# A change to a kernel

A Trainium2 kernel in Tile. Each change is traced through the code before it is run; then its result is given, and at the end why.

## The inputs

From the reference program:

~~~python
D_MODEL = 1024
BATCH = 1
SEQ = 1024
DEPTH = 1
EPS = 1e-6
Q_BLOCK = 128
H_A = 8
QK_NOPE = 128
QK_ROPE = 64
V_DIM = 128
Q_LORA = 256
KV_LORA = 128
ROPE_THETA = 10000.0
H_B = 16
KV_B = 4
GROUP = H_B // KV_B
HD_B = 64
WINDOW = 128
NUM_BUCKETS = 32
MAX_DISTANCE = 128
D_FF = 2816
CONV_W = 3
W_IN_SIZES = (Q_LORA, KV_LORA + QK_ROPE, H_B * HD_B, KV_B * HD_B, KV_B * HD_B, D_MODEL, D_MODEL)
W_IN_COLS = sum(W_IN_SIZES)
W_IN_SPLITS = tuple(int(s) for s in np.cumsum(W_IN_SIZES)[:-1])
kernel_name = "hybrid_mla_swa_gated_convffn_encoder"
_drawn_inputs = setup_inputs
def setup_inputs(seed: int = 0) -> dict:
    key = jax.random.key(seed)
    ks = jax.random.split(key, 20)
    f32 = jnp.float32
    L = DEPTH
    def nrm(k, shape, scale):
        return jax.random.normal(k, shape, f32) * scale
    def gain(k, shape):
        return 1.0 + 0.05 * jax.random.normal(k, shape, f32)
    return {
        "x": jax.random.normal(ks[0], (BATCH, SEQ, D_MODEL), f32),
        "positions": jnp.arange(SEQ, dtype=jnp.int32),
        "norm1_g": gain(ks[1], (L, D_MODEL)),
        "w_in": nrm(ks[2], (L, D_MODEL, W_IN_COLS), D_MODEL ** -0.5),
        "q_a_norm_g": gain(ks[3], (L, Q_LORA)),
        "w_q_b": nrm(ks[4], (L, Q_LORA, H_A * (QK_NOPE + QK_ROPE)), Q_LORA ** -0.5),
        "kv_a_norm_g": gain(ks[5], (L, KV_LORA)),
        "w_kv_b": nrm(ks[6], (L, KV_LORA, H_A * (QK_NOPE + V_DIM)), KV_LORA ** -0.5),
        "rel_bias": nrm(ks[7], (NUM_BUCKETS, H_B), 0.5),
        "sinks": nrm(ks[8], (L, H_B), 0.5),
        "w_out": nrm(ks[9], (L, D_MODEL, D_MODEL), D_MODEL ** -0.5),
        "norm2_g": gain(ks[10], (L, D_MODEL)),
        "w_up": nrm(ks[11], (L, D_MODEL, 2 * D_FF), D_MODEL ** -0.5),
        "conv_w": nrm(ks[12], (L, CONV_W, 2 * D_FF), CONV_W ** -0.5),
        "conv_b": nrm(ks[13], (L, 2 * D_FF), 0.02),
        "w_down": nrm(ks[14], (L, D_FF, D_MODEL), D_FF ** -0.5),
        "final_norm_g": gain(ks[15], (D_MODEL,)),
    }
def setup_inputs(seed=0):
    import zlib
    import numpy as np
    out = dict(_drawn_inputs(seed))
    spreads = {}
    factors = {'norm1_g': 6.766,
     'q_a_norm_g': 8.0,
     'kv_a_norm_g': 8.0,
     'sinks': 8.0,
     'conv_b': 22.712,
     'norm2_g': 8.0}
    for name, (base, spread) in spreads.items():
        noise = np.random.default_rng([zlib.crc32(name.encode()), seed]).standard_normal(out[name].shape)
        drawn = base * np.exp(spread * noise) if base else spread * noise
        out[name] = __import__('jax').numpy.asarray(drawn.astype(out[name].dtype))
    for name, factor in factors.items():
        out[name] = (out[name] * factor).astype(out[name].dtype)
    return out
~~~

## The kernel

This version passes the check below. Parts that the changes do not touch are left out, as marked.

~~~python
import math
from contextlib import ExitStack
import numpy as np
import concourse.bass as bass
import concourse.tile as tile
from concourse import mybir
from concourse._compat import with_exitstack
from concourse.masks import make_identity
F32 = mybir.dt.float32
BF16 = mybir.dt.bfloat16
F32R = mybir.dt.float32r
I32 = mybir.dt.int32
# ... lines 13 to 15 left out
PSUM = bass.MemoryType.PSUM
P = 128
S = 1024
D = 1024
NT = S // P
KD = D // P
EPS = 1e-6
H_A = 8
NOPE = 128
ROPE = 64
# ... lines 26 to 29 left out
KV_B = 4
HD_B = 64
WINDOW = 128
D_FF = 2816
NF = D_FF // P
SPAN = P + 2 * WINDOW
HQ = P // 2
BAND = HQ + 2 * WINDOW
LAT = Q_LORA + KV_LORA + ROPE
C_Q = LAT
C_K = C_Q + H_B * HD_B
C_V = C_K + KV_B * HD_B
C_GA = C_V + KV_B * HD_B
C_GB = C_GA + D
TW = 512
MASKED = -1e30
INV_2PI = 1.0 / (2.0 * math.pi)
C1 = 3217.0 / 512.0
C2 = float(np.round((2.0 * math.pi - C1) * 2.0**27) / 2.0**27)
C3 = float(np.float32(2.0 * math.pi - C1 - C2))
# ... lines 50 to 64 stand in the diff
    return ap.bitcast(F32)
@with_exitstack
def encoder_layer(ctx, tc, x, positions, norm1_g, w_in, q_a_norm_g, w_q_b, kv_a_norm_g, w_kv_b,
                  rel_bias, sinks, w_out, norm2_g, w_up, conv_w, conv_b, w_down, final_norm_g,
                  onehot, freq, out):
    nc = tc.nc
    x, w_in, w_q_b, w_kv_b = x[0], w_in[0], w_q_b[0], w_kv_b[0]
    w_out, w_up, conv_w, w_down, out = w_out[0], w_up[0], conv_w[0], w_down[0], out[0]
    cp = ctx.enter_context(tc.tile_pool(name="cp", bufs=1))
    wp = ctx.enter_context(tc.tile_pool(name="wp", bufs=1))
    dp = ctx.enter_context(tc.tile_pool(name="dp", bufs=1, space=bass.MemoryType.DRAM))
    ga_d = [dp.tile([P, S], F32, name=f"ga_d{t}") for t in range(KD)]
    mb_d = [dp.tile([P, S], F32, name=f"mb_d{t}") for t in range(KD)]
    mx_d = [dp.tile([P, 4, 2, KD, P], F32, name=f"mx_d{j}") for j in range(2)]
    mx_l = dp.tile([P, 4, 2, P], F32, name="mx_l")
# ... lines 80 to 87 left out
    def weights(src, a, b, pool=None):
        raw = wp.tile([P, a, b], F32, tag="raw", bufs=2, name="raw")
        nc.sync.dma_start(raw, src)
        n = 4 if pool is None else 1
        hi = (pool or wp).tile([P, a, b], F32R, tag="whi", bufs=n, name="whi")
        lo = (pool or wp).tile([P, a, b], F32R, tag="wlo", bufs=n, name="wlo")
        nc.scalar.copy(hi, raw)
        for i in range(0, a, a // 2):
            q = slice(i, i + a // 2)
            nc.gpsimd.tensor_tensor(lo[:, q], raw[:, q], f32(hi[:, q]), op=ALU.subtract)
        return hi, lo
    def weights4(src, a, b, c):
        raw = wp.tile([P, a, b, c], F32, tag="raw", bufs=2, name="raw")
        for i in range(a):
            nc.sync.dma_start(raw[:, i], src[:, i])
        hi = wp.tile([P, a, b, c], F32R, tag="whi", bufs=4, name="whi")
        lo = wp.tile([P, a, b, c], F32R, tag="wlo", bufs=4, name="wlo")
        nc.scalar.copy(hi, raw)
        for i in range(a):
            nc.gpsimd.tensor_tensor(lo[:, i], raw[:, i], f32(hi[:, i]), op=ALU.subtract)
        return hi, lo
    def columns(w, c0, n, pool=None):
        k = w.shape[0] // P
        return weights(w[:, c0:c0 + n].rearrange("(k p) c -> p k c", p=P), k, n, pool)
    def split(hi, lo, src):
        nc.scalar.copy(hi, src)
        nc.vector.tensor_tensor(lo, src, f32(hi), op=ALU.subtract)
    def three(ps, terms):
        n = len(terms)
        for i, (a, b) in enumerate(terms):
            nc.tensor.matmul(ps, a, b, start=(i == 0), stop=(i == n - 1))
    ident = cp.tile([P, P], F32, name="ident")
    make_identity(nc, ident)
# ... lines 121 to 124 left out
    def rstd_of(pool, sumsq, n, tag="rstd"):
        r = pool.tile([P, 1], F32, tag=tag, bufs=4, name="rstd")
        nc.scalar.activation(r, sumsq, AF.Sqrt, bias=epst, scale=1.0 / n)
# ... lines 128 to 130 left out
    def row(pool, src, n, name):
        t = pool.tile([P, n], F32, name=name)
        nc.sync.dma_start(t, bass.AP(src.tensor, src.offset, [[0, P], [1, n]]))
# ... lines 134 to 143 left out
    def rope(dst, src, cs, sn, t1, t2):
        for lo_, sign in ((0, -1.0), (hr, 1.0)):
            a, b = src[..., lo_:lo_ + hr], src[..., hr - lo_:ROPE - lo_]
            nc.vector.tensor_tensor(t1[..., lo_:lo_ + hr], a, cs, op=ALU.mult)
            nc.vector.scalar_tensor_tensor(t2[..., lo_:lo_ + hr], b, sign, sn, op0=ALU.mult, op1=ALU.mult)
        nc.vector.tensor_tensor(dst, t1, t2, op=ALU.add)
    c0 = ExitStack()
    hp = c0.enter_context(tc.tile_pool(name="hp", bufs=1, side="right"))
# ... lines 152 to 154 left out
    for j in range(2):
        ht_h.append(big([P, KD, 512], f"ht_h{j}"))
        ht_l.append(big([P, KD, 512], f"ht_l{j}"))
    with ExitStack() as p0:
        rp = p0.enter_context(tc.tile_pool(name="rp", bufs=1))
        ps = p0.enter_context(tc.tile_pool(name="ps0", bufs=1, space=PSUM))
# ... lines 161 to 163 left out
        def load_x(i):
            xts.append(rp.tile([P, D], F32, tag="xt", bufs=4, name="xt"))
            nc.sync.dma_start(xts[i], x[i * P:(i + 1) * P, :])
        def load_wl(j):
            raw = rp.tile([P, 2, LAT], F32, tag="wraw", bufs=4, padded_shape=[P, 2, 512], name="wlraw")
            nc.sync.dma_start(raw, w_in[2 * P * j:2 * P * (j + 1), :LAT].rearrange("(k p) c -> p k c", p=P))
            hi = rp.tile([P, 2, LAT], F32R, name=f"wlhi{j}")
            lo = rp.tile([P, 2, LAT], F32R, name=f"wllo{j}")
            wl.append((hi, lo, raw))
        def wl_hi(j, eng):
            hi, _, raw = wl[j]
            if eng is nc.scalar:
                eng.copy(hi, raw)
            else:
                eng.tensor_copy(hi, raw)
        def wl_lo(j, eng):
            hi, lo, raw = wl[j]
            eng.tensor_tensor(lo, raw, f32(hi), op=ALU.subtract)
        warm = ps.tile([P, 512], F32, tag="pj", bufs=4, name="warm")
        for _ in range(WARM):
            nc.tensor.matmul(warm[:, :P], ident, ident, start=True, stop=True)
# ... lines 185 to 187 left out
        nc.sync.dma_start(n1row, bass.AP(norm1_g.tensor, norm1_g.offset, [[0, P], [1, D]]))
# ... lines 189 to 196 left out
        def scaled(i):
# ... lines 198 to 201 left out
            nc.scalar.activation(junk, xts[i], AF.Square, accum_out=ss)
            rs[i] = rstd_of(cp, ss, D)
        def normed(i):
            xt = xts[i]
            for c in range(2 if i == 0 else 1):
                c = slice(c * 512, (c + 1) * 512) if i == 0 else slice(0, D)
                nc.vector.scalar_tensor_tensor(xt[:, c], xt[:, c], rs[i], n1row[:, c], op0=ALU.mult, op1=ALU.mult)
            pt = pts[i] = ps.tile([P, KD, P], F32, tag="pt", bufs=2, name="pt")
            for k in range(KD):
                nc.tensor.transpose(pt[:, k, :], xt[:, k * P:(k + 1) * P], ident)
        def parted(i):
            hf, tok = i // 4, slice(i % 4 * P, (i % 4 + 1) * P)
            split(ht_h[hf][:, :, tok], ht_l[hf][:, :, tok], pts.pop(i))
        pjs = {}
        def latents(i, ks=range(KD)):
            if i not in pjs:
                pjs[i] = ps.tile([P, 512], F32, tag="pj", bufs=4, name="pj")
            tok = slice(i % 4 * P, (i % 4 + 1) * P)
            for k in ks:
                wh, wlo = wl[k // 2][0][:, k % 2, :], wl[k // 2][1][:, k % 2, :]
                th, tl = ht_h[i // 4][:, k, tok], ht_l[i // 4][:, k, tok]
                for j, (a, b) in enumerate(((th, wh), (th, wlo), (tl, wh))):
# ... lines 224 to 246 left out
        tp = ps.tile([P, 512], F32, tag="pj", bufs=4, name="tp")
# ... lines 248 to 251 left out
        for t in range(KD):
            if t < KD:
                tb_d[t] = dp.tile([2, HQ, TW], F32, name=f"tb_d{t}")
                nc.sync.dma_start(tb_d[t], tc_d[2 * t:2 * t + 2, None, :].broadcast_to([2, HQ, TW]))
        srow = row(rp, sinks, H_B, "srow")
        for j in range(2):
            rows = slice(j * HQ, (j + 1) * HQ)
            nc.vector.tensor_scalar(nsink[rows], srow[rows].rearrange("p (t j) -> p t j", j=2)[:, :, j], -1.0, None,
                                    op0=ALU.mult)
# ... lines 261 to 265 left out
        def absorb_load():
            for src in (wq_v[:, 0, :, :NOPE], wq_v[:, 1, :, :NOPE], kv_w[:, :, :NOPE]):
                raw = rp.tile([P, H_A, NOPE], F32, tag="wraw", bufs=4, name="wqn")
                nc.sync.dma_start(raw, src)
                wqn.append(raw)
        def absorb_turn(h):
            pw = ps.tile([P, 4, P], F32, tag="pj", bufs=4, name="pw")
            for k in range(3):
                nc.tensor.transpose(pw[:, k, :], wqn[k][:, h, :], ident)
            wt = wts[h] = rp.tile([P, 3, P], F32, tag="wt", bufs=2, name="wt")
            nc.scalar.copy(wt, pw[:, :3])
        def absorb(h):
            wt = wts.pop(h)
            pm = ps.tile([P, 4, P], F32, tag="pj", bufs=4, name="pm")
# ... lines 280 to 284 left out
        def rope_tables():
            pos_i = rp.tile([P, NT], I32, tag="wt", bufs=2, padded_shape=[P, 3 * P], name="pos_i")
# ... lines 287 to 290 left out
            nc.sync.dma_start(frow, bass.AP(freq.tensor, freq.offset, [[0, P], [1, hr]]))
            shape = [P, NT, hr]
            ang = rp.tile(shape, F32, name="ang")
            nc.vector.tensor_tensor(ang, pos_f[:, :, None].broadcast_to(shape),
                                    frow[:, None, :].broadcast_to(shape), op=ALU.mult)
            kk = rp.tile(shape, F32, name="kk")
            nc.vector.tensor_scalar(kk, ang, INV_2PI, MAGIC, op0=ALU.mult, op1=ALU.add)
            nc.vector.tensor_scalar(kk, kk, MAGIC, None, op0=ALU.subtract)
            kh_ = rp.tile(shape, F32, name="kh_")
            nc.vector.tensor_scalar(kh_, kk, 1.0 / 4096.0, MAGIC, op0=ALU.mult, op1=ALU.add)
            nc.vector.tensor_scalar(kh_, kh_, MAGIC, 4096.0, op0=ALU.subtract, op1=ALU.mult)
            nc.vector.tensor_tensor(kk, kk, kh_, op=ALU.subtract)
            for c in (C1, C2, C3):
                for part in (kh_, kk):
                    nc.vector.scalar_tensor_tensor(ang, part, -c, ang, op0=ALU.mult, op1=ALU.add)
            nc.vector.tensor_scalar(ang, ang, PI_IN, -PI_IN, op0=ALU.min, op1=ALU.max)
            ab = rp.tile(shape, F32, name="ab")
            nc.vector.scalar_tensor_tensor(ab, ang, -1.0, ang, op0=ALU.mult, op1=ALU.max)
            nc.scalar.activation(sinv, ang, AF.Sin)
            nc.scalar.activation(cosv, ab, AF.Sin, bias=half_pi, scale=-1.0)
        def tile_step(i):
# ... lines 312 to 324 left out
            if i == TAB:
# ... lines 326 to 328 left out
            pj = pjs.pop(i)
# ... lines 330 to 332 left out
            nc.scalar.activation(jq, pj[:, :Q_LORA], AF.Square, accum_out=sq)
            nc.scalar.activation(jq[:, :KV_LORA], pj[:, Q_LORA:c_kr], AF.Square, accum_out=sk)
# ... lines 335 to 337 left out
            nc.vector.scalar_tensor_tensor(lat[:, :Q_LORA], pj[:, :Q_LORA], rq, qg, op0=ALU.mult, op1=ALU.mult)
            nc.vector.scalar_tensor_tensor(lat[:, Q_LORA:], pj[:, Q_LORA:c_kr], rk, kg, op0=ALU.mult, op1=ALU.mult)
            nc.vector.tensor_copy(kr[:, i, :], pj[:, c_kr:LAT])
            (nc.gpsimd if i == NT - 1 else nc.sync).dma_start(lat_d[i], lat)
            if i >= NT - 2:
                j = slice(0, 4) if i == NT - 2 else slice(4, NT)
                kt1, kt2 = [rp.tile([P, 4, ROPE], F32, tag="jq", bufs=2, name="kt") for _ in range(2)]
# ... lines 345 to 354 left out
        ptc = ps.tile([P, 512], F32, tag="pj", bufs=4, name="ptc")
        for j in range(4):
            nc.tensor.transpose(ptc[:, j * 2 * NF:(j + 1) * 2 * NF], cwr[:, j], ident[:2 * NF, :2 * NF])
# ... lines 358 to 364 left out
    def absorb_into(u, pair, pj):
        qs[u] = pair
        h, hf = u % H_A, u // H_A
        tok = slice(hf * 512, (hf + 1) * 512)
        terms = []
        for k in range(2):
            wh, wlo = [w[:, k, h % 4] for w in wqk[u // 4]]
            terms += [(wh, lt["h"][:, k, tok]), (wh, lt["l"][:, k, tok]), (wlo, lt["h"][:, k, tok])]
        three(pj, terms)
        split(pair[0], pair[1], pj)
    with ExitStack() as pa:
        ap_ = pa.enter_context(tc.tile_pool(name="ap_", bufs=1, reuse_waits="tile"))
        ps = pa.enter_context(tc.tile_pool(name="psA", bufs=1, space=PSUM, reuse_waits="tile"))
        def project(w, hf, post):
            hi, lo = w()
            pj = ps.tile([P, 512], F32, tag="pj", bufs=3, name="pj")
            tok = slice(hf * 512, (hf + 1) * 512)
            for k in range(KD):
                for j, (a, b) in enumerate(((hi, ht_h[hf]), (hi, ht_l[hf]), (lo, ht_h[hf]))):
# ... lines 384 to 388 left out
        def once(c0):
            got = []
            def w():
                if not got:
                    got.append(columns(w_in, c0, P))
# ... lines 394 to 396 left out
        def keys(g):
            w = once(C_K + g * HD_B)
            def post(pj, tok):
                if tok.start == 0:
                    for gg in (g, g + 1):
                        kws[gg] = [ap_.tile([P, S], F32R, tag="kw", bufs=4, name="kw") for _ in range(2)]
                for j in range(2):
                    kh, kl = kws[g + j]
                    a = slice(j * HD_B, (j + 1) * HD_B)
                    b = slice((1 - j) * HD_B, (2 - j) * HD_B)
# ... lines 407 to 412 left out
        def queries(t):
            w = once(C_Q + t * P)
            def post(pj, tok):
                hf = tok.start // 512
                qss[t, hf] = ap_.tile([P, 512 // HQ, 2, HQ], F32R, tag="qs", bufs=4, name="qs")
                for j in range(2):
                    q_ = qss[t, hf][:, :, j]
                    a = slice(j * HD_B, (j + 1) * HD_B)
                    b = slice((1 - j) * HD_B, (2 - j) * HD_B)
                    src = pj[a, :].rearrange("p (m c) -> p m c", c=HQ)
                    nc.scalar.mul(q_[a], src, HD_B ** -0.5)
                    nc.vector.scalar_tensor_tensor(q_[b], src, HD_B ** -0.5, f32(q_[a]),
                                                   op0=ALU.mult, op1=ALU.subtract)
            return [project(w, hf, post) for hf in range(2)]
        gts = {}
        def gates(t, name, c0):
            w = once(c0 + t * P)
            def post(pj, tok):
                hf = tok.start // 512
                g_ = ap_.tile([P, 512], F32, tag="g", bufs=6, name="g")
                gts[t, name, hf] = g_
                nc.vector.tensor_copy(g_, pj)
                if (name, hf) == ("a", 1):
                    for nm_, h_ in (("b", 0), ("b", 1), ("a", 0), ("a", 1)):
                        nc.scalar.activation(gts[t, nm_, h_], gts[t, nm_, h_], AF.Sigmoid)
                    for h_ in range(2):
                        nc.sync.dma_start(ga_d[t][:, h_ * 512:(h_ + 1) * 512], gts.pop((t, "a", h_)))
            return [project(w, hf, post) for hf in range(2)]
        ltiles = []
        def load_lt(n):
            while len(ltiles) < min(n, NT):
                lt_ = ap_.tile([P, c_kr], F32, tag="ob", bufs=3, padded_shape=[P, 512], name="ltile")
                nc.sync.dma_start(lt_, lat_d[len(ltiles)])
                ltiles.append(lt_)
        load_lt(1)
        vw = ap_.tile([P, NT, KV_B, 2 * HD_B], F32R, name="vw")
        def values():
            wv = [columns(w_in[4 * P * j:4 * P * (j + 1)], C_V, KV_B * HD_B) for j in range(2)]
            for i in range(NT):
                tok = slice(i % 4 * P, (i % 4 + 1) * P)
                pj = ps.tile([P, 512], F32, tag="pj", bufs=3, name="pv")
                pv = pj[:, :KV_B * HD_B]
                terms = []
                for k in range(KD):
                    wh, wlo = wv[k // 4][0][:, k % 4, :], wv[k // 4][1][:, k % 4, :]
                    th, tl = ht_h[i // 4][:, k, tok], ht_l[i // 4][:, k, tok]
                    terms += [(th, wh), (th, wlo), (tl, wh)]
                three(pv, terms)
                split(vw[:, i, :, :HD_B], vw[:, i, :, HD_B:], pv.rearrange("p (g d) -> p g d", d=HD_B))
                yield
        def rotated():
            wr = weights4(wq_v[:, :, :, NOPE:], 2, H_A, ROPE)
            def turn(*srcs):
                pt = ps.tile([P, 512], F32, tag="sc", bufs=2, name="ptq")
                for c, src in enumerate(srcs):
                    nc.tensor.transpose(pt[:, c * P:(c + 1) * P], src, ident)
                return pt.rearrange("p (c t) -> p c t", t=P)
            def turned_q(i, t1):
                pf = turn(*[t1[:, 2 * c:2 * c + 2] for c in range(4)])
                qt_ = ap_.tile([P, H_A, P], F32R, tag="qs", bufs=4, name="qt_")
                for j in range(2):
                    a = slice(j * ROPE, (j + 1) * ROPE)
                    b = slice((1 - j) * ROPE, (2 - j) * ROPE)
                    nc.scalar.copy(qt_[a, j::2], pf[a])
                    nc.vector.tensor_tensor(qt_[b, j::2], pf[a], f32(qt_[a, j::2]), op=ALU.subtract)
                nc.sync.dma_start(qr_d[i // 4][:, :, i % 4 * P:(i % 4 + 1) * P], f32(qt_))
            last = None
            parts = {}
            krr = ap_.tile([P, NT, 2, ROPE], F32, tag="qs", bufs=4, name="krr")
            for j in range(0, NT, 4):
                j = slice(j, j + 4)
                nc.gpsimd.tensor_copy(krr[:, j], kr[:, j, None, :].broadcast_to([P, 4, 2, ROPE]))
            def prep(i):
                tok = slice(i * P, (i + 1) * P)
                load_lt(i + 3)
                pq = turn(*[ltiles[i][:, c * P:(c + 1) * P] for c in range(3)], krr[:, i])
                lh = ap_.tile([P, 4, P], F32R, tag="pth", bufs=2, name="lth")
                ll = ap_.tile([P, 4, P], F32R, tag="ptl", bufs=2, name="ltl")
                split(lh, ll, pq)
                nc.sync.dma_start(lt_d[0][:, :, tok], f32(lh))
                nc.sync.dma_start(lt_d[1][:, :, tok], f32(ll))
                parts[i] = lh, ll
            prep(0)
            for i in range(NT):
                yield
                lh, ll = parts.pop(i)
                pj = ps.tile([P, 512], F32, tag="pj", bufs=3, name="pjr")
                pr = pj.rearrange("p (h c) -> p h c", c=ROPE)
                terms = []
                for k in range(2):
                    terms += [(lh[:, k], wr[0][:, k]), (lh[:, k], wr[1][:, k]), (ll[:, k], wr[0][:, k])]
                three(pr, terms)
                if i + 1 < NT:
                    prep(i + 1)
                if last is not None:
                    turned_q(i - 1, last)
                sh = [P, H_A, ROPE]
                t1 = ap_.tile(sh, F32, tag="g", bufs=6, name="t1")
                t2 = ap_.tile(sh, F32, tag="g", bufs=6, name="t2")
                hsh = [P, H_A, hr]
                rope(t1, pr, cosv[:, i, None, :].broadcast_to(hsh), sinv[:, i, None, :].broadcast_to(hsh), t1, t2)
# ... lines 514 to 517 left out
        def dense_start(j):
            if j == 1:
                for j in range(2):
                    lt[j] = big([P, H_A, 512], f"qr{j}")
                    for c in range(0, H_A, 2):
                        nc.sync.dma_start(f32(lt[j][:, c:c + 2]), qr_d[j][:, c:c + 2])
                return
            for nm_, d_ in (("h", lt_d[0]), ("l", lt_d[1])):
                lt[nm_] = big([P, 4, S], "lt_" + nm_)
                for c in range(4):
                    nc.sync.dma_start(f32(lt[nm_][:, c]), d_[:, c])
            return
            yield
        def absorb_early(u):
            raw = wp.tile([P, 2, 512], F32R, tag="raw", bufs=2, name="qearly")
            absorb_into(u, [raw[:, j] for j in range(2)], ps.tile([P, 512], F32, tag="pj", bufs=3, name="pje"))
            return
            yield
        bts = {}
        obs = {}
        sts = {}
        pts_ = {}
        def around(n):
            lo_k, hi_k = max(n - 1, 0), min(n + 1, NT - 1)
            return lo_k, hi_k - lo_k + 1
        def s1(t, n):
            g = t // 2
            if n == 0:
                bt = bts[t] = ap_.tile([P, BAND], F32, tag="bt", bufs=2, name="bt")
                for j in range(2):
                    nc.sync.dma_start(bt[j * HQ:(j + 1) * HQ],
                                      bass.AP(tb_d[t].tensor, tb_d[t].offset + j * HQ * TW + P - 1,
                                              [[TW - 1, HQ], [1, BAND]]))
            bt = bts[t]
            lo_k, nk = around(n)
            st = sts[t, n] = ap_.tile([P, 2, SPAN + 1], F32, tag="st", bufs=3, name="st")
            nm = cp.tile([P, 2], F32, tag="nm", bufs=4, name="nm")
            sm = cp.tile([P, 2], F32, tag="sm", bufs=4, name="sm")
            spans = []
            for e in range(2):
                q0 = (2 * n + e) * HQ
                k0, k1 = max(q0 - WINDOW, 0), min(q0 + HQ + WINDOW, S)
                spans.append((k0, k1, k0 - lo_k * P, k1 - lo_k * P, k0 - q0 + WINDOW))
            ends = [e * (SPAN + 1) + spans[e][3] for e in range(2)]
            flat = st.rearrange("p e c -> p (e c)")
            nc.gpsimd.tensor_copy(flat[:, ends[0]:ends[1] + 1:ends[1] - ends[0]],
                                  nsink[:, t:t + 1].broadcast_to([P, 2]))
            for e in range(2):
                k0, k1, a, b, c0 = spans[e]
                m = 2 * n + e
                sc = ps.tile([P, 512], F32, tag="sc", bufs=2, name="sc")
                q_ = qss[t, m // 8][:, m % 8].rearrange("p j q -> p (j q)")
                three(sc[:, :k1 - k0], [(q_, kws[g][0][:, k0:k1]), (q_, kws[g][1][:, k0:k1])])
                nc.vector.tensor_tensor_reduce(
                    out=st[:, e, a:b], in0=sc[:, :k1 - k0], in1=bt[:, c0:c0 + k1 - k0], scale=-1.0,
                    scalar=nsink[:, t:t + 1], op0=ALU.add, op1=ALU.min, accum_out=nm[:, e:e + 1])
                nc.scalar.activation(st[:, e, a:b + 1], st[:, e, a:b + 1], AF.Exp, bias=nm[:, e:e + 1],
                                     scale=-1.0, accum_out=sm[:, e:e + 1])
                if a > 0:
                    nc.gpsimd.memset(st[:, e, :a], 0.0)
                if b < nk * P:
                    nc.gpsimd.memset(st[:, e, b:nk * P], 0.0)
            ri = cp.tile([P, 2], F32, tag="ri", bufs=4, name="ri")
            nc.vector.reciprocal(ri, sm)
            if spans[0][3] - spans[0][2] == spans[1][3] - spans[1][2]:
                w = spans[0][3] - spans[0][2]
                step = SPAN + 1 + spans[1][2] - spans[0][2]
                pn = flat[:, spans[0][2]:]
                pn = bass.AP(pn.tensor, pn.offset, [pn.ap[0], [step, 2], [1, w]])
                nc.gpsimd.tensor_tensor(pn, pn, ri[:, :, None].broadcast_to([P, 2, w]), op=ALU.mult)
            else:
                for e in range(2):
                    _, _, a, b, _ = spans[e]
                    nc.gpsimd.tensor_tensor(st[:, e, a:b], st[:, e, a:b], ri[:, e:e + 1].broadcast_to([P, b - a]),
                                            op=ALU.mult)
        def s2(t, n):
            st = sts.pop((t, n))
            _, nk = around(n)
            pt = ps.tile([P, 4, 2, P], F32, tag="pt", bufs=1, name="ptw")
            for c in range(nk):
                for e in range(2):
                    nc.tensor.transpose(pt[:, c, e, :], st[:, e, c * P:(c + 1) * P], ident)
            pth = ap_.tile([P, 3, 2, P], F32R, tag="pth", bufs=2, name="pth")
            ptl = ap_.tile([P, 3, 2, P], F32R, tag="ptl", bufs=2, name="ptl")
            split(pth[:, :nk], ptl[:, :nk], pt[:, :nk])
            pts_[t, n] = pth, ptl
        def s3(t, n):
            pth, ptl = pts_.pop((t, n))
            lo_k, nk = around(n)
            g = t // 2
            hf, nn = n // 4, n % 4
            if nn == 0:
                obs[t, hf] = ap_.tile([P, 512], F32, tag="ob", bufs=3, name="ob")
            ob = obs[t, hf]
            q0 = slice(nn * P, (nn + 1) * P)
            po = ps.tile([P, 512], F32, tag="po", bufs=1, name="po")
            terms = []
            for c in range(nk):
                v = vw[:, lo_k + c, g, :]
                terms += [(v, pth[:, c]), (v, ptl[:, c])]
            pov = po[:, :2 * P].rearrange("p (e j q) -> p e j q", j=2, q=HQ)
            three(po[:, :2 * P], terms)
            t2 = ap_.tile([HD_B, 2, 2, HQ], F32, tag="t2", bufs=2, name="t2")
            nc.scalar.copy(t2, pov[HD_B:])
            for j in range(2):
                nc.vector.tensor_tensor(ob[j * HD_B:(j + 1) * HD_B, q0].rearrange("p (e q) -> p e q", q=HQ),
                                        pov[:HD_B, :, j], t2[:, :, j], op=ALU.add)
            if n == NT - 1:
                for hf in range(2):
                    ob = obs.pop((t, hf))
                    nc.vector.tensor_tensor(ob, ob, gts.pop((t, "b", hf)), op=ALU.mult)
                    nc.sync.dma_start(mb_d[t][:, hf * 512:(hf + 1) * 512], ob)
        def drain(gen):
            for _ in gen:
                pass
        rot = rotated()
        next(rot)
        for _ in values():
            next(rot, None)
        drain(rot)
        for gen in keys(0):
            drain(gen)
        q0_ = queries(0)
        drain(q0_[0])
        s1(0, 0)
        drain(q0_[1])
        def steps():
            for t in range(KD):
                gb, ga = gates(t, "b", C_GB), gates(t, "a", C_GA)
                if t < KD - 1:
                    q_ = queries(t + 1)
                    gens = [gb[0], gb[1], ga[0], q_[0], ga[1], q_[1]]
                    total = 24
                    if t % 4 == 3:
                        gens += keys((t + 1) // 2)
                        total = 32
                else:
                    gens = [gb[0], ga[0], dense_start(0), gb[1], ga[1], dense_start(1)] + [absorb_early(u) for u in range(PRE)]
                    total = END
                chain_ = (None for gen in gens for _ in gen)
                done, pos = 0, 0
                for n in range(NT):
                    for stage in range(3):
                        if stage == 0:
                            if n + 1 < NT:
                                s1(t, n + 1)
                            elif t + 1 < KD:
                                s1(t + 1, 0)
                        elif stage == 1:
                            s2(t, n)
                        elif n > 0:
                            s3(t, n - 1)
                        elif t > 0:
                            s3(t - 1, NT - 1)
                        pos += 1
                        while done < math.ceil(total * pos / 24):
# ... lines 674 to 681 left out
        with tc.manual_schedule(engines={mybir.EngineType.PE}):
            while next(todo) != (KD - 1, MANUAL):
# ... lines 684 to 693 left out
    x2_d = [[dp.tile([P, 512], F32, name=f"x2_d{i}_{cf}") for cf in range(2)] for i in range(NT)]
    tiles = [(0, i) for i in range(NT)] + [(1, i) for i in (6, 7, 2, 3, 0, 4, 1, 5)]
    wos = {0: [], 1: []}
    mparts = {}
    def load_mixed(n):
# ... lines 699 to 701 left out
        t = [cc1.tile([P, KD, P], F32R, tag="mh", bufs=5, name="mh") for _ in range(2)]
# ... lines 703 to 714 left out
    def out_product(n, py, xt):
        cf, i = tiles[n]
        cols = slice(cf * 512, (cf + 1) * 512)
        m = mparts[i]
        terms = []
        for j, (wh, wlo) in wos[cf]:
            for k in range(2):
                mh, ml = m[0][2 * j + k], m[1][2 * j + k]
                terms += [(mh, wh[:, k]), (mh, wlo[:, k]), (ml, wh[:, k])]
        three(py, terms)
        add(nc.vector, xt, py, xt)
        nc.sync.dma_start(x2_d[i][cf], xt)
    with ExitStack() as pb:
        bp = pb.enter_context(tc.tile_pool(name="bp", bufs=1, reuse_waits="tile"))
        ps = pb.enter_context(tc.tile_pool(name="psB", bufs=1, space=PSUM, reuse_waits="tile"))
        lt_h, lt_l = lt["h"], lt["l"]
        scale = 1.0 / math.sqrt(NOPE + ROPE)
        def absorbed(u):
            pair = [bp.tile([P, 512], F32R, tag="q", bufs=4, name="q") for _ in range(2)]
            absorb_into(u, pair, ps.tile([P, 512], F32, tag="pj", bufs=1, name="pjq"))
        pes = {}
        def scores(i):
# ... lines 737 to 739 left out
            q0 = slice(qt * P, (qt + 1) * P)
            sc = ps.tile([P, S], F32, tag="sc", bufs=2, name="sc")
            for kf in range(2):
                kc = slice(kf * 512, (kf + 1) * 512)
                three(sc[:, kc], [(qh[:, q0], lt_h[:, 2, kc]), (qh[:, q0], lt_l[:, 2, kc]), (ql[:, q0], lt_h[:, 2, kc]),
                                  (qr[:, h, q0], lt_h[:, 3, kc]), (qr[:, h, q0], lt_l[:, 3, kc])])
            nm = cp.tile([P, 1], F32, tag="nmb", bufs=4, name="nmb")
            nc.vector.tensor_reduce(nm, sc, axis=AX.X, op=ALU.max, negate=True)
            nms = cp.tile([P, 1], F32, tag="nms", bufs=4, name="nms")
            nc.vector.tensor_scalar(nms, nm, scale, None, op0=ALU.mult)
            sm = cp.tile([P, 1], F32, tag="smb", bufs=4, name="smb")
            pe = pes[i] = bp.tile([P, S], F32, tag="p", bufs=3, name="p")
            nc.scalar.activation(pe, sc, AF.Exp, bias=nms, scale=scale, accum_out=sm)
            ri = cp.tile([P, 1], F32, tag="rib", bufs=4, name="rib")
            nc.vector.reciprocal(ri, sm)
            nc.gpsimd.tensor_tensor(pe, pe, ri.broadcast_to([P, S]), op=ALU.mult)
        pT = {}
        def turned(i):
            u, qt = i // 4, i % 4
            pe = pes.pop(i)
            if qt == 0:
                pT[u] = [[bp.tile([P, 4, 512], F32R, tag="pT", bufs=4, name="pT") for _ in range(2)] for _ in range(2)]
            qq = slice(qt * P, (qt + 1) * P)
            for gk in range(2):
                pt = ps.tile([P, 4, P], F32, tag="pt", bufs=2, name="pt")
                for c in range(4):
                    kcol = (gk * 4 + c) * P
                    nc.tensor.transpose(pt[:, c, :], pe[:, kcol:kcol + P], ident)
                split(pT[u][0][gk][:, :, qq], pT[u][1][gk][:, :, qq], pt)
        ocs = {}
        def weighted(u):
            th, tl = pT.pop(u)
            po = ps.tile([P, 512], F32, tag="po", bufs=1, name="po")
            terms = []
            for gk in range(2):
                for c in range(4):
                    vh, vl = ct[0][:, gk * 4 + c, :], ct[1][:, gk * 4 + c, :]
                    terms += [(vh, th[gk][:, c, :]), (vh, tl[gk][:, c, :]), (vl, th[gk][:, c, :])]
            three(po, terms)
            oh_, ol_ = [bp.tile([P, 512], F32R, tag="oc", bufs=2, name="oc") for _ in range(2)]
            split(oh_, ol_, po)
            ocs[u] = oh_, ol_
        def mixed(u):
            h, hf = u % H_A, u // H_A
            tok = slice(hf * 512, (hf + 1) * 512)
            oh_, ol_ = ocs.pop(u)
            pj = ps.tile([P, 512], F32, tag="pj", bufs=1, name="pjo")
            wh, wlo = wv[0][:, h, :], wv[1][:, h, :]
            three(pj, [(wh, oh_), (wh, ol_), (wlo, oh_)])
            gat = bp.tile([P, 512], F32, tag="gat", bufs=1, name="gat")
            nc.sync.dma_start(gat, ga_d[h][:, tok])
            mbt = bp.tile([P, 512], F32, tag="mbt", bufs=1, name="mbt")
            nc.sync.dma_start(mbt, mb_d[h][:, tok])
            nc.vector.tensor_tensor(gat, pj, gat, op=ALU.mult)
            if u == ni // 4 - 1:
                late_mixed.extend([cc1.tile([P, 512], F32R, tag="tt", bufs=2, name="late") for _ in range(2)])
# ... lines 796 to 804 left out
            for j, src in enumerate((gat, mbt)):
# ... lines 806 to 813 left out
        split(ct[0], ct[1], cv)
        wvr = wp.tile([P, H_A, VD], F32, tag="raw", bufs=2, name="wvr")
# ... lines 816 to 821 left out
        def out_early(n):
            xt = bp.tile([P, 512], F32, tag="q", bufs=4, name="xt")
            nc.sync.dma_start(xt, x[tiles[n][1] * P:(tiles[n][1] + 1) * P, :512])
            out_product(n, ps.tile([P, S], F32, tag="sc", bufs=2, name="pyb")[:, :512], xt)
            load_mixed(n + 2)
        for i in range(ni):
# ... lines 828 to 839 left out
            if i in (ni - 16, ni - 14, ni - 12, ni - 7):
                j = len(wos[0])
                wos[0].append((j, columns(w_out[2 * P * j:2 * P * (j + 1)], 0, 512)))
# ... lines 843 to 845 left out
            if i == ni - 1:
                for j in range(2):
                    wo_raw.append(wp.tile([P, 2, 512], F32, tag="raw", bufs=2, name="wo_raw"))
# ... lines 849 to 856 left out
    hq = c0.enter_context(tc.tile_pool(name="hq", bufs=1, side="right", reuse_waits="tile"))
# ... lines 858 to 877 left out
                a = wp.tile([P, S], F32, tag="raw", bufs=2, name="ra")
                w = wp.tile([P, D], F32, tag="raw", bufs=2, name="rw")
# ... lines 880 to 883 left out
                a = dpool["raw"].tile([P, S], F32, tag="ra", bufs=6, name="ra")
                w = dpool["raw"].tile([P, D], F32, tag="rw", bufs=6, name="rw")
# ... lines 886 to 900 left out
    def preps2(group):
# ... lines 902 to 911 left out
        for phase, pair in todo_:
            if pair not in raws:
                raw_down(pair)
            a0, w0, a1, w1 = raws[pair]
            a11, a21, a12, a22 = a0[:, :512], a0[:, 512:], a1[:, :512], a1[:, 512:]
# ... lines 917 to 948 left out
    def preps(f):
# ... lines 950 to 957 left out
        if f == 0:
            wv_, sp_ = [dpool["xp"].tile([P, KD, P], F32, tag="xt", bufs=3, name="wu") for _ in range(2)]
# ... lines 960 to 984 left out
    gens = [preps(f) for f in range(NF)]
    first = [0, 0, 1] + [0] * 5 + [1] * 6
    todo = (p for g in [(next(gens[f]) for f in first)] + gens[2:] for p in g)
    todo2 = (p for group in groups for p in preps2(group))
    ready = []
    def operand_next():
        p = next(todo, None)
        if p is not None:
            ready.append(p)
# ... lines 994 to 998 left out
        return ready.pop(0)
    bxs, byz = {}, {}
    c3 = ExitStack()
    ps = c3.enter_context(tc.tile_pool(name="psC", bufs=1, space=PSUM, reuse_waits="tile"))
    with ExitStack() as pc:
# ... lines 1004 to 1008 left out
        def second(i, xt, end=False):
            hn = cc.tile([P, D], F32, tag="hn", bufs=2, name="hn")
            ss = cp.tile([P, 1], F32, tag="ss", bufs=4, name="ss2")
            nc.scalar.activation(hn, xt, AF.Square, accum_out=ss)
            r = rstd_of(cp, ss, D)
            nc.vector.scalar_tensor_tensor(hn, xt, r, n2row[0], op0=ALU.mult, op1=ALU.mult)
            pt = ps.tile([P, KD, P], F32, tag="pt", bufs=3, name="pt")
            for k in range(KD):
                nc.tensor.transpose(pt[:, k], hn[:, k * P:(k + 1) * P], ident)
            turns[i] = pt
            q = slice(i % 4 * P, (i % 4 + 1) * P)
            def put(c, src, eng):
                hi, lo = hs[c][:, 0, :, q], hs[c][:, 1, :, q]
                nc.scalar.copy(hi, src)
                sub(eng, lo, src, f32(hi))
# ... lines 1024 to 1026 left out
            if i < 4:
                put(B11, pt[:, :4], nc.vector)
                put(B21, pt[:, 4:], nc.vector)
            elif not end:
                put(B22, pt[:, 4:], nc.vector)
            if (i + 4) % NT not in turns:
                return
            p0, p1 = turns.pop(i % 4), turns.pop(i % 4 + 4)
# ... lines 1035 to 1051 left out
        waiting = []
        xts = {}
        def load_x(n):
# ... lines 1055 to 1058 left out
            cols = slice(cf * 512, (cf + 1) * 512)
            nc.sync.dma_start(xt[:, cols], x[i * P:(i + 1) * P, cols])
        def late_weights():
            wo_late = hq.tile([P, 4, 2, 512], F32, tag="hs", bufs=3, name="wo_late")
            for j in (2, 3):
                wo_raw.append(wo_late[:, j])
                nc.sync.dma_start(wo_raw[j], w_out[2 * P * j:2 * P * (j + 1), 512:].rearrange("(k p) c -> p k c", p=P))
        def rest(n):
# ... lines 1067 to 1073 left out
            if n == NT - 1:
                n2row.append(row(cc, norm2_g, D, "n2row"))
            if n == NT:
                for j in range(4):
                    hi = wp.tile([P, 2, 512], F32R, tag="whi", bufs=4, name="whi")
                    lo = wp.tile([P, 2, 512], F32R, tag="wlo", bufs=4, name="wlo")
                    nc.scalar.copy(hi, wo_raw[j])
                    sub(nc.vector, lo, wo_raw[j], f32(hi))
                    wos[1].append((j, (hi, lo)))
                hs.extend([hq.tile([P, 2, 4, 512], F32R, tag="hs", bufs=3, name=f"hs{j}") for j in range(4, 7)])
            xt = xts.pop(n)
            out_product(n, ps.tile([P, 512], F32, tag="py", bufs=2, name="py"), xt[:, cf * 512:(cf + 1) * 512])
            if cf == 1:
                if waiting:
                    second(*waiting.pop())
                waiting.append((i, xt))
# ... lines 1090 to 1096 left out
        ready += [next(todo) for _ in range(3)]
        second(*waiting.pop(), True)
        for f in (0, 1):
            bxs[f] = ps.tile([P, 512], F32, tag="py", bufs=2, name="bx")
        byz[0] = ps.tile([P, 2, 512], F32, tag="pt", bufs=3, name="byz")
        for bank, j, c in ((bxs[0], 0, B11), (bxs[1], 1, B11), (byz[0][:, 0], 0, B21)):
            product(bank, ready.pop(j), c, True)
        ready += [next(todo) for _ in range(5)]
    c1.close()
    with ExitStack() as pd:
        dd = pd.enter_context(tc.tile_pool(name="dd", bufs=1, reuse_waits="tile"))
        dpool["dd"] = dd
        ready += [next(todo) for _ in range(LEAD - len(ready))]
        def conv(c, f):
# ... lines 1111 to 1114 left out
            nc.scalar.activation(t, c, AF.Identity, bias=cw[:, 3, f:f + 1], scale=cw[:, 1, f:f + 1])
            nc.vector.scalar_tensor_tensor(t[:, 1:], c[:, :S - 1], cw[:, 0, f:f + 1], t[:, 1:],
                                           op0=ALU.mult, op1=ALU.add)
            nc.vector.scalar_tensor_tensor(t[:, :S - 1], c[:, 1:], cw[:, 2, f:f + 1], t[:, :S - 1],
                                           op0=ALU.mult, op1=ALU.add)
# ... lines 1120 to 1124 left out
        T0h, T1h = slice(0, 512), slice(512, S)
        def unit(f):
            if f not in bxs:
                bxs[f] = ps.tile([P, 512], F32, tag="py", bufs=2, name="bx")
                product(bxs[f], operand_next(), B11, True)
            if f not in byz:
                byz[f] = ps.tile([P, 2, 512], F32, tag="pt", bufs=3, name="byz")
                product(byz[f][:, 0], operand_next(), B21, True)
            bx, by, bz = bxs.pop(f), byz[f][:, 0], byz.pop(f)[:, 1]
# ... lines 1134 to 1150 left out
            nc.vector.tensor_tensor(tg, tg, tv, op=ALU.mult)
            if f < NF - 1:
                nc.sync.dma_start(act_d[f], tg)
            else:
                last_act.append(tg)
# ... lines 1156 to 1159 left out
    c0.close()
    with ExitStack() as pe_:
        for name in ("op", "x2", "part", "raw"):
            dpool[name] = pe_.enter_context(tc.tile_pool(name="d_" + name, bufs=1, reuse_waits="tile"))
        ps = pe_.enter_context(tc.tile_pool(name="psE", bufs=1, space=PSUM, reuse_waits="tile"))
        next(todo2)
        x2 = [dpool["x2"].tile([P, D], F32, name=f"x2_{i}") for i in range(NT)]
        for _ in range(2):
# ... lines 1168 to 1174 left out
        halves = (slice(0, 512), slice(512, D))
        def finish_first(i, c):
            y = dpool["raw"].tile([P, D], F32, tag="ra", bufs=6, name="y")
            part, b = [cp.tile([P, 1], F32, tag=t_, bufs=4, name=t_) for t_ in ("ssr", "ssb")]
            nc.scalar.activation(y[:, halves[c]], x2[i][:, halves[c]], AF.Square, accum_out=part)
            nc.vector.tensor_scalar(b, part, 1.0 / D, EPS, op0=ALU.mult, op1=ALU.add)
            nc.gpsimd.tensor_tensor(x2[i][:, halves[c]], x2[i][:, halves[c]], fgrow[:, halves[c]], op=ALU.mult)
            late[i] = y, b
        def finish(i, c):
            y, b = late.pop(i)
            part = cp.tile([P, 1], F32, tag="ss", bufs=4, name="ss5")
            nc.scalar.activation(y[:, halves[c]], x2[i][:, halves[c]], AF.Square, accum_out=part)
            r = cp.tile([P, 1], F32, tag="rstd", bufs=4, name="rstd")
            nc.scalar.activation(r, part, AF.Sqrt, bias=b, scale=1.0 / D)
            r2 = cp.tile([P, 1], F32, tag="rstd2", bufs=4, name="rstd2")
            nc.vector.reciprocal(r2, r)
            nc.vector.scalar_tensor_tensor(y[:, halves[c]], x2[i][:, halves[c]], r2, fgrow[:, halves[c]],
                                           op0=ALU.mult, op1=ALU.mult)
# ... lines 1193 to 1196 left out
        for gi, group in enumerate(groups):
# ... lines 1198 to 1200 left out
            for bank, phase, outs in phases:
                up_ = phase in (0, 1, 3)
                opers = []
                for pair in group:
                    next(todo2, None)
                    opers.append(ready2.pop((phase, pair)))
# ... lines 1207 to 1209 left out
                for j, tp in turns_:
                    if up_ and j == 0:
                        banks[bank, tp] = ps.tile([P, 512], F32, tag=bank, bufs=4, name="b" + bank)
# ... lines 1213 to 1243 left out
def kernel(**inputs):
# ... lines 1245 to 1251 left out
    for name, a in given.items():
        arrays[f"in_{name}_dram"] = a
        args.append(nc.dram_tensor(f"in_{name}_dram", a.shape, mybir.dt.from_np(a.dtype), kind="ExternalInput").ap())
    for i, (shape, dtype) in enumerate(_OUTS):
        dt = mybir.dt.from_np(np.dtype(dtype))
        args.append(nc.dram_tensor(f"out_{i}_dram", shape, dt, kind="ExternalOutput").ap())
# ... lines 1258 to 1262 left out
~~~

## The check

Each version is built for the chip and then run in the instruction-level simulator with its race detector on. The run must end, and the outputs must be finite and agree with the reference within bounds. A version can fail by a data race, a semaphore race, a deadlock, NaN or inf, wrong values, a read of memory that it has not written, or a refusal by the build. The simulator fills memory that was never written with NaN and refuses most reads of bytes that still belong to an earlier tile. Tile gives a tile its slot at its first write; tiles of one tag take their slots in the order in which the code first writes them, while other ready work may be reordered; a deadlock over slots is found when the kernel is built. The race detector takes semaphore waits and drains, with what follows from them, as order. Queue order serves between TensorE's matmuls and transposes, except in the row-tile case below; on another engine it does not order a compute instruction's write after an earlier compute instruction's read, whatever the distance. It also counts as data races, when nothing orders them, two engines on one PSUM bank and 32-partition quadrant, reads included; two matmuls from different row tiles of one tiling mode into one bank and quadrant; and two Pool instructions in which different Q7 cores both read or both write the same 16 partitions, the cores being counted from each operand's start partition. A wait on an engine's compute instruction covers its earlier compute instructions. Most reads of SBUF or PSUM bytes last written under another tensor's name are refused, padding included.

## Change 1, to the kernel above

~~~diff
--- before.py
+++ after.py
@@ -50,15 +50,15 @@
 WARM = 16
 LATE = 6
 SHARE = 1
-TAB = 4
+TAB = 3
 HELD = 3
 SECOND = 'PE'.split()
 FIRST = "PE Activation".split()
-PRE = 1
-END = 20
+PRE = 3
+END = 18
 ABS = 2
 EARLY = 3
-MANUAL = 5
+MANUAL = 6
 MAGIC = 12582912.0
 PI_IN = 3.1415925
 def f32(ap):
~~~

### Trace

1. The diff changes constants only. `TAB` 4→3 moves `rope_tables()` one trip earlier in `tile_step` (tags `wt`, tiles `ang`, `kk`, `kh_`, `ab`). `PRE` 1→3 puts `absorb_early(0..2)` in the last generator list (`wp` tag `raw`, PSUM `pj` of psA). `END` 20→18 changes the pace of that list. `MANUAL` 5→6 extends the PE manual schedule to the mark (7, 6).

2. TAB. `pos_i` takes a `wt` slot of 2, padded to `[P, 3 * P]`, the size of the `absorb_turn` tiles. `sinv` and `cosv` are made from positions and `freq` alone, and `kr` is rotated only under `if i >= NT - 2`. The call at trip 3 instead of 4 still writes the tables before trip 6. Lines 326 to 328 are left out; nothing printed makes trip 3 special.

3. END. At t=7 the list holds four gate generators. Six generators make `total = 24` elsewhere, so each yields 4 times, 16 in all. `dense_start` and `absorb_early` return before their `yield`. The 17th `next` therefore runs `dense_start(1)` and every `absorb_early`. With END=20, ceil(20·pos/24) reaches 17 at pos 20; with END=18 it needs pos 22, which is n=7, stage 0. At pos 24 the count is 18, so the whole list still runs. Gates b get their Sigmoid by the 16th yield, so `s3(7, 7)` still finds its `gts`.

4. MANUAL. PE code order is kept one n longer. The early absorptions at n=7 come after that mark, so this hunk adds no pinned wait to them; the exact yield values are in unseen lines.

5. PRE, first two trips. `raw = wp.tile([P, 2, 512], F32R, tag="raw", bufs=2, name="qearly")` is 4 KiB per partition, and its two halves become `qs[u]` through `qs[u] = pair`. It is therefore no staging buffer: it lives until the `scores` of unit u have read `qh` and `ql`. Unit u is four query tiles (`u, qt = i // 4, i % 4` in `turned`), so qearly 0 is read by scores(0..3) and qearly 1 by scores(4..7). Formerly one held tile left the other slot for `wvr`. Now u=0 and u=1 take both slots.

6. PRE, third trip. u=2 does its 6 matmuls into `pje`; `split` then starts with `nc.scalar.copy(hi, src)` into the third qearly. That first write needs a slot, the earliest being that of qearly 0, which is free only after the matmuls of scores(3). Is that alone a cycle? Not yet: scores(0..3) come later in code but do not read qearly 2, and ready work may be passed ahead. The link must come through another resource.

7. PSUM. psA uses `sc` 2 banks, `pj` 3, `pt` `[P, 4, 2, P]` 2, `po` 1, all 8. psB uses `sc` `[P, S]` 2×2, `pt` 2, `pj` 1, `po` 1, again all 8. Every psB slot thus lies on psA banks, and `reuse_waits="tile"` makes a psB tile wait for the old tile on its bytes. `pje` of u=2 stays live until its split is done, and that waits on scores(3).

8. Placement. In psA the first tag used is `sc` (`turn` inside the first `next(rot)`), then `pj`: banks 0-1, then 2-4, if laid out by first use. In psB, `sc` at the front would cover banks 0-3. The `pj` tiles before the third `pje` are 8 `pjr`, 8 `pv`, 4 for keys, 16 for queries, 32 for gates and 2 `pje`, 70 together. 70 mod 3 = 1 gives bank 3 under rotation, inside the second psB `sc` slot. Under the same rotation scores(0..3) would use both `sc` slots between them. Then scores would wait for `pje` u=2, whose split waits for `raw`, which waits for scores(3): a cycle. The layout rule and the first psB tile are not printed, so the bank is likely rather than proved.

9. Is `wvr` a second cycle? It follows in tag `raw` and needs the slot of qearly 1, freed after scores(7). Scores(7) needs turned(4), which needs weighted(0) through `pT` bufs=4, and weighted(0) does not need `wv`. `mixed(0)` does, but `oc` bufs=2 stalls only weighted(1), beyond scores(7). With free ordering this closes.

10. Weighing. The TAB, END and MANUAL hunks look harmless. Three long-lived tiles in a two-slot tag, with an undrained PSUM bank under psB, most probably lock at build time. Slot waits would hold the order of data, so wrong values or a race are less likely. Forecast: deadlock, short of certain because of the unseen placement.

Verdict before the run: it deadlocks (chance of passing: 17 in 100).

### Result

The version deadlocked.

~~~text
DeadlockException: Deadlock detected!
Tile qearly_5788 (needed by I-5796, InstTensorCopy from kernel.py::113) is waiting for a slot of tag 'raw' of pool 'wp' (bufs=2); all of that tag's slots are held by qearly_5768, qearly_5778.
Tile gat_6370 (needed by I-6371, InstDMACopy from kernel.py::790) is waiting for a slot of tag 'gat' (without tag= or offset=, a tile's tag is its name) of pool 'bp' (bufs=1); all of that tag's slots are held by gat_6164.
Tile mbt_6372 (needed by I-6373, InstDMACopy from kernel.py::792) is waiting for a slot of tag 'mbt' (without tag= or offset=, a tile's tag is its name) of pool 'bp' (bufs=1); all of that tag's slots are held by mbt_6166.
If the tiles on a line above must be live at the same time, raise bufs= for their tag or give some of them another tag.
  line 1258, in kernel: with tile.TileContext(nc, schedule_with_timeline_sim=True) as tc:
~~~

## Trying a fix

Steps 5 and 6 found it: qearly_5788, needed by I-5796, is unit 2 waiting in `raw` (bufs=2) behind qearly_5768 and qearly_5778, which `PRE = 3` keeps for units 0 and 1. The `gat` and `mbt` lines are likely downstream. One repair is to give the two added tiles other slots.

~~~diff
--- before.py
+++ after.py
@@ -530,5 +530,5 @@
             yield
         def absorb_early(u):
-            raw = wp.tile([P, 2, 512], F32R, tag="raw", bufs=2, name="qearly")
+            raw = wp.tile([P, 2, 512], F32R, tag=("raw", "whi", "wlo")[u], bufs=(2, 4, 4)[u], name="qearly")
             absorb_into(u, [raw[:, j] for j in range(2)], ps.tile([P, 512], F32, tag="pj", bufs=3, name="pje"))
             return
~~~

Tag `raw` again holds one early unit, as in the passing version, and `wvr` finds a slot. Units 1 and 2 take one 4 KiB slot each of `whi` and `wlo`, where the last gates need two of four. They are released after scores(7) and scores(11), before the `w_out` columns at ni - 16. The risk is a left-out holder of those tags, or an unseen loop line that assumes fewer early units. Chance of passing: 77 in 100.

The patched version passed the check.

The run confirms that the two added pairs fit in `whi` and `wlo`; it ended with right values, though the patched version was not run on a chip. The patch cures the fault for the check and keeps `PRE = 3`. It gives up one slot of each tag until the scores of units 1 and 2, and its tuples serve at most three early units. No hunk was proven alone. The patch leaves the `gat` and `mbt` tiles at one slot each and the build went through, which bears out that their waits were downstream of the wait in `raw`.

## Why change 1 failed

The deciding rule comes from the code and the build message: a tile that needs a slot of a full tag waits until a holder's last access, read or write, is done, and a holder whose last access cannot run before that tile never gives its slot up. `PRE = 1` protected these lines, since one slot of `raw` stayed free. The message does not name what kept unit 0's scores from running.

On a chip. The build stops while the instructions are being ordered, so no program exists and nothing reaches a chip.

The trace in hindsight. Steps 5 and 6 decided it, and both hold. The 70 earlier `pj` tiles recount to 8 + 8 + 4 + 16 + 32 + 2, and both PSUM pools recount to 8 banks. Step 8 rests on a guessed bank layout and rotation; the result confirms a cycle but not that link, and a fixed Activation order, which `FIRST = "PE Activation".split()` may hint at, would close it as well. Step 9 assumed free ordering, and no run had both slots of `raw` held with a third tile placed elsewhere, so it is not shown that the tile of unit 1 had to move as well. The patched version kept the lines of steps 2, 3 and 4 and passed, so those hunks do no harm together with it.

To carry over. When a constant raises the number of tiles made early in a shared tag, count those still live against `bufs` and find the last access that frees the first. If that access is written after the tile that needs the slot, look for anything that makes it wait for that tile, such as a bank, a slot of another tag, a data dependence or an engine order.
